# A change to a kernel

A Trainium2 kernel in raw Bass. Each change is traced through the code before it is run; then its result is given, and at the end why.

## The inputs

From the reference program:

~~~python
D_MODEL = 1024
BATCH = 1
SEQ = 256
DEPTH = 1
DEC_BATCH = 1
DEC_SEQ = 512
PAST_LEN = 128
D_MIX = D_MODEL
MLA_HEADS = 8
MLA_NOPE = 64
MLA_ROPE = 32
MLA_V = 64
Q_RANK = 256
KV_RANK = 128
DIFF_HEADS = 4
DIFF_HEAD_DIM = 64
DIFF_ROT = DIFF_HEAD_DIM // 4
ROPE_THETA = 500000.0
Q_BLOCK = 128
N_GROUPS = 4
EXPERTS_PER_GROUP = 8
N_EXPERTS = N_GROUPS * EXPERTS_PER_GROUP
TOP_K_IN_GROUP = 2
EXPERT_FF = 256
EPS = 1e-6
D_DIFF_QK = DIFF_HEADS * 2 * DIFF_HEAD_DIM
D_DIFF_V = DIFF_HEADS * 2 * DIFF_HEAD_DIM
SPLIT_POINTS = (Q_RANK, Q_RANK + KV_RANK, Q_RANK + KV_RANK + MLA_ROPE,
                Q_RANK + KV_RANK + MLA_ROPE + D_DIFF_QK,
                Q_RANK + KV_RANK + MLA_ROPE + 2 * D_DIFF_QK)
D_IN = Q_RANK + KV_RANK + MLA_ROPE + 2 * D_DIFF_QK + D_DIFF_V
kernel_name = "hybrid_mla_diffattn_hmoe_encoder"
_drawn_inputs = setup_inputs
def setup_inputs(seed: int = 0) -> dict:
    key = jax.random.key(seed)
    ks = jax.random.split(key, 24)
    L = DEPTH
    def w(k, shape, fan_in):
        return jax.random.normal(k, shape, jnp.float32) * (fan_in ** -0.5)
    def gain(k, shape):
        return 1.0 + 0.02 * jax.random.normal(k, shape, jnp.float32)
    return {
        "x_prompt": jax.random.normal(ks[0], (BATCH, SEQ, D_MODEL), jnp.float32),
        "x_sample": jax.random.normal(ks[1], (DEC_BATCH, DEC_SEQ, D_MODEL), jnp.float32),
        "attn_norm": gain(ks[2], (L, D_MODEL)),
        "w_in": w(ks[3], (L, D_MODEL, D_IN), D_MODEL),
        "q_norm": gain(ks[4], (L, Q_RANK)),
        "w_uq": w(ks[5], (L, Q_RANK, MLA_HEADS * (MLA_NOPE + MLA_ROPE)), Q_RANK),
        "kv_norm": gain(ks[6], (L, KV_RANK)),
        "w_ukv": w(ks[7], (L, KV_RANK, MLA_HEADS * (MLA_NOPE + MLA_V)), KV_RANK),
        "diff_lq1": 0.1 * jax.random.normal(ks[8], (L, DIFF_HEAD_DIM), jnp.float32),
        "diff_lk1": 0.1 * jax.random.normal(ks[9], (L, DIFF_HEAD_DIM), jnp.float32),
        "diff_lq2": 0.1 * jax.random.normal(ks[10], (L, DIFF_HEAD_DIM), jnp.float32),
        "diff_lk2": 0.1 * jax.random.normal(ks[11], (L, DIFF_HEAD_DIM), jnp.float32),
        "diff_subln": gain(ks[12], (L, 2 * DIFF_HEAD_DIM)),
        "w_out": w(ks[13], (L, D_MIX, D_MODEL), D_MIX),
        "ffn_norm": gain(ks[14], (L, D_MODEL)),
        "router_group": w(ks[15], (L, D_MODEL, N_GROUPS), D_MODEL),
        "router_group_bias": 0.01 * jax.random.normal(ks[16], (L, N_GROUPS), jnp.float32),
        "router_expert": w(ks[17], (L, D_MODEL, N_EXPERTS), D_MODEL),
        "router_expert_bias": 0.01 * jax.random.normal(ks[18], (L, N_EXPERTS), jnp.float32),
        "w_gate": w(ks[19], (L, N_EXPERTS, D_MODEL, EXPERT_FF), D_MODEL),
        "w_up": w(ks[20], (L, N_EXPERTS, D_MODEL, EXPERT_FF), D_MODEL),
        "w_down": w(ks[21], (L, N_EXPERTS, EXPERT_FF, D_MODEL), EXPERT_FF),
        "final_norm": gain(ks[22], (D_MODEL,)),
    }
def setup_inputs(seed=0):
    import zlib
    import numpy as np
    out = dict(_drawn_inputs(seed))
    spreads = {}
    factors = {'q_norm': 4.303,
     'kv_norm': 5.174,
     'diff_lk1': 39.951,
     'diff_lq2': 38.404,
     'router_group_bias': 38.384,
     'router_expert_bias': 16.583,
     'final_norm': 7.959,
     'diff_subln': 8.0,
     'ffn_norm': 6.256}
    for name, (base, spread) in spreads.items():
        noise = np.random.default_rng([zlib.crc32(name.encode()), seed]).standard_normal(out[name].shape)
        drawn = base * np.exp(spread * noise) if base else spread * noise
        out[name] = __import__('jax').numpy.asarray(drawn.astype(out[name].dtype))
    for name, factor in factors.items():
        out[name] = (out[name] * factor).astype(out[name].dtype)
    return out
~~~

## The kernel

This version passes the check below. Parts that the changes do not touch are left out, as marked.

~~~python
import math
from contextlib import ExitStack
import numpy as np
import concourse.bass as bass
from concourse import mybir
P = 128
D = 1024
S_PROMPT, S_SAMPLE = 256, 512
T = S_PROMPT + S_SAMPLE
NT = T // P
DC = D // P
Q_RANK, KV_RANK, ROPE = 256, 128, 32
# ... lines 13 to 20 left out
NE = NG * EPG
# ... lines 22 to 27 left out
SLOTS = 64
NBLK = T // SLOTS
RING = 6
NGRP = -(-NE // RING)
YBUF = 3
# ... lines 33 to 36 left out
for _n, _w in (("ident", P), ("upper", P), ("cos_m", 4 * 16), ("sin_m", 4 * 16), ("cos_d", 4 * 8),
# ... lines 38 to 43 left out
def constants():
# ... lines 45 to 48 left out
    put("ident", np.eye(P))
    put("upper", np.triu(np.ones((P, P)), 1))
    for rot, cn, sn in ((ROPE, "cos_m", "sin_m"), (ROT, "cos_d", "sin_d")):
        half = rot // 2
        inv = np.float32(THETA) ** (-np.arange(half, dtype=np.float32) / np.float32(half))
        ang = np.arange(S_SAMPLE, dtype=np.float32)[:, None] * inv.astype(np.float32)[None, :]
        put(cn, np.cos(ang).reshape(4, P, half).transpose(1, 0, 2))
        put(sn, np.sin(ang).reshape(4, P, half).transpose(1, 0, 2))
# ... lines 57 to 59 left out
    put("steps", SLOTS * np.arange(1, NBLK))
    put("pack", 16.0 ** np.arange(RING))
    put("eps", EPS)
    put("iota_slot", np.arange(P) % SLOTS)
# ... lines 64 to 66 left out
    put("y_off", 4 * T + np.arange(P)[:, None] // SLOTS)
# ... lines 68 to 79 left out
N_UNITS = len(UNITS)
# ... lines 81 to 98 left out
def build(nc, A):
# ... lines 100 to 107 left out
    with ExitStack() as ctx:
# ... lines 109 to 112 left out
        psum = ctx.enter_context(nc.psum_tensor("banks", [P, 8, 512], f32))
        def bank(b):
            return psum[:, b, :]
# ... lines 116 to 118 left out
            def take(self, words):
                a = self.at
                self.at += words
                assert self.at <= self.end, (self.at, self.end)
                return arena[:, a:a + words]
# ... lines 124 to 145 left out
        def is_last(g, s):
            return isinstance(g, int) and g * RING + s == NE - 1
# ... lines 148 to 154 left out
        ident = const("ident")
# ... lines 156 to 165 left out
        rs = k.take(NT)
# ... lines 167 to 180 left out
        rope_t = m.take(4 * P)
        kpe_t = m.take(4 * 16 + ROPE)
        junk = m.take(512).bitcast(bf16)
        junk_l = m.take(192).bitcast(bf16)
        lam_in = m.take(4 * DD)
        lam_t = m.take(DD)
        lam_s = m.take(4)
        m = Area(M0, WORDS)
        p_tok = [m.take(1024).rearrange("p (a n) -> p a n", a=2) for _ in range(3)]
        pT = [m.take(1024).rearrange("p (a k n) -> p a k n", a=2, k=4) for _ in range(2)]
        od = [m.take(512).rearrange("p (q n) -> p q n", q=4) for _ in range(2)]
        mx = m.take(8).rearrange("p (u a) -> p u a", a=2)
        nbias = m.take(8).rearrange("p (u a) -> p u a", a=2)
        l_sum = m.take(12).rearrange("p (u a) -> p u a", a=2)
        rl = m.take(12).rearrange("p (u a) -> p u a", a=2)
        cmix = m.take(2)
        so = m.take(8)
        ro = m.take(8)
        junk_o = m.take(64).bitcast(bf16)
        m = Area(M0, WORDS)
# ... lines 201 to 207 stand in the diff
        m1_all = m.take(NT * NE).rearrange("p (t e) -> p t e", t=NT)
        m2_all = m.take(NT * NE).rearrange("p (t e) -> p t e", t=NT)
        macc = m.take(NT * NE).rearrange("p (t e) -> p t e", t=NT)
        r_g = m.take(3 * NG)
        r_e = m.take(4 * NE)
        slot_f = m.take(2)
        rank_f = m.take(2)
# ... lines 215 to 221 stand in the diff
        pk = m.take(NGRP * RING)
        logit = m.take(NT * (NG + NE)).rearrange("p (t e) -> p t e", t=NT)
        m = Area(WORDS - DC * (NG + NE) - DC, WORDS)
        w_r = m.take(DC * (NG + NE)).rearrange("p (c n) -> p c n", c=DC)
        gain_cols = m.take(DC)
        packed_i = k.take(2 * NGRP).bitcast(i32)
        ids_sb = const_sb[:, CONST["upper"][0]:CONST["rev_g"][0]].bitcast(u32)[:, 0:NBLK * NE]
        m = Area(M0, WORDS)
        x_pair = [m.take(D) for _ in range(RING // 2 + 1)]
        x_rows = [x_pair[i // 2][(i % 2) * SLOTS:(i % 2 + 1) * SLOTS, :] for i in range(RING + 1)]
        x_eT = [m.take(DC * SLOTS).rearrange("p (c n) -> p c n", c=DC) for _ in range(3)]
        silu_t = m.take(P)
        h_tok = m.take(P)
        h_T = m.take(P)
        m = Area(W0 + SLOT_W, QKV0)
        y_sb = [m.take(512) for _ in range(YBUF + 1)]
        m = Area(QKV0, R0)
        y_rows = m.take(2 * NT * D).rearrange("p (i d) -> p i d", i=2 * NT)
        gain_fin = m.take(D)
        junk_e = m.take(512).bitcast(bf16)
# ... lines 242 to 253 left out
        dve_chain = sem("dve_chain")
# ... lines 255 to 299 left out
        h2_stored = [sem(f"h2_stored{i}") for i in range(2)]
# ... lines 301 to 310 left out
        select_ready = sem("select_ready")
        chosen_psum = sem("chosen_psum")
        chosen_rows = sem("chosen_rows")
# ... lines 314 to 326 left out
        id_ready = sem("id_ready")
        rows_in = [sem(f"rows_in{i}") for i in range(RING + 1)]
        xeT_psum = sem("xeT_psum")
# ... lines 330 to 368 left out
        def members(g):
            return range(min(RING, NE - g * RING)) if isinstance(g, int) else range(RING)
        def rsqrt(engine, link, scratch, dst, src, n, scale):
            x, hx, t = (scratch[:, i * 8:i * 8 + n] for i in range(3))
            link(engine.tensor_scalar(x, src, scale, EPS, ALU.mult, ALU.add))
            link(engine.tensor_scalar(dst.bitcast(i32), x.bitcast(i32), -0.5, float(MAGIC), ALU.mult, ALU.add))
            link(engine.tensor_scalar(hx, x, -0.5, None, ALU.mult))
            for step in range(3):
                link(engine.tensor_tensor(t, dst, dst, ALU.mult))
                link(engine.tensor_tensor(t, t, hx, ALU.mult))
                if engine is nc.gpsimd:
                    link(engine.tensor_scalar(t, t, 1.5, None, ALU.add))
                    last = engine.tensor_tensor(dst, t, dst, ALU.mult)
                else:
                    last = engine.scalar_tensor_tensor(dst, t, 1.5, dst, ALU.add, ALU.mult)
# ... lines 384 to 387 left out
        def _(sp):
            sp.dma_start(gain_in, A["attn_norm"].rearrange("o (p c) -> (o p) c", c=DC)).then_inc(gain_loaded, 16)
            sp.dma_start(xgT[:, 0, :, :], A["xT"][:, 0, :, :]).then_inc(xT_in[0], 16)
            for i, what in enumerate((win_in[0], win0_rest_in)):
                c = slice(i * DC // 2, (i + 1) * DC // 2)
# ... lines 393 to 416 left out
            sp.dma_start(ids_dram.rearrange("(b r e) o -> r b (e o)", b=NBLK, e=NE),
                         yids_sb[0:SLOTS, :].rearrange("r (b e) -> r b e", b=NBLK)).then_inc(ids_zeroed, 16)
# ... lines 419 to 421 left out
            def load_expert(g, s):
# ... lines 423 to 425 left out
                later = not isinstance(g, int) or g > 0 and not last
                def paced(what, slot, back):
                    if later:
                        turn = g + (slot - back) // RING + 1
                        sp.wait_ge(what[(slot - back) % RING], 16 * turn)
                        sp.sem_inc(waited, 1)
                if later:
                    sp.wait_ge(last_done, e - RING + 1)
                    sp.sem_inc(waited, 1)
# ... lines 435 to 459 left out
            sp.wait_ge(chosen_psum, 1)
            load_expert(NGRP - 1, members(NGRP - 1)[-1])
            sp.wait_ge(ids_scattered, 2 * NT * 16)
            for h in range(2):
                sp.dma_start(yids_sb[h * SLOTS:(h + 1) * SLOTS, NE:].rearrange("r (b e) -> r b e", e=NE),
# ... lines 465 to 487 left out
            for h in range(2):
                sp.wait_ge(final_ready, NT + h)
                half = slice(h * 512, (h + 1) * 512)
                sp.dma_start(out[:, half], y_rows[:, 2 * NT - 2, half]).then_inc(out_stored, 16)
            sp.wait_ge(out_stored, (NT + 1) * 16)
        @block.gpsimd
        def _(pool):
            chain = [0]
            def link(ins):
                chain[0] += 1
                ins.then_inc(pool_chain, 1)
                pool.wait_ge(pool_chain, chain[0])
            def rotary(x1, x2, cos, sin, t, shape):
# ... lines 501 to 506 left out
                chain[0] += 4
                pool.wait_ge(pool_chain, chain[0])
                link(pool.tensor_tensor(x1, a[0], a[1], ALU.subtract))
                return pool.tensor_tensor(x2, a[2], a[3], ALU.add)
            def angle(name, t, half):
                tt = t if t < 2 else t - 2
                return const(name)[:, tt * half:(tt + 1) * half].unsqueeze(1)
# ... lines 514 to 578 left out
            for t in range(NT):
                pool.wait_ge(h2_ready, t + 1)
                pool.dma_start(h2_dram[t * P:(t + 1) * P, :], h2[t % 2]).then_inc(h2_stored[t % 2], 16)
# ... lines 582 to 585 left out
            pool.wait_ge(h2_stored[0], 3 * 16)
            pool.wait_ge(h2_stored[1], 3 * 16)
            def await_count(what, count):
                pool.wait_ge(what, count)
                pool.sem_inc(waited, 1)
            def gather(i, ids, column, ready, count):
                pool.tensor_copy(id_cur[0:SLOTS, i:i + 1], ids[0:SLOTS, bass.ds(column, 1)]).then_inc(ready, 1)
                await_count(ready, count)
                pool.indirect_dma_start(x_rows[i], None, h2_dram,
                                        bass.IndirectOffsetOnAxis(ap=id_cur[0:SLOTS, i:i + 1], axis=0),
                                        bounds_check=T - 1, oob_is_err=False).then_inc(rows_in[i], 16)
            def scatter(i, column, ready, count):
                pool.tensor_copy(yid_cur[:, i:i + 1], yids_sb[:, bass.ds(column, 1)]).then_inc(ready, 1)
                await_count(ready, count)
                pool.indirect_dma_start(y_dram, bass.IndirectOffsetOnAxis(ap=yid_cur[:, i:i + 1], axis=0), y_sb[i],
                                        None, bounds_check=4 * T - 1, oob_is_err=False).then_inc(y_stored[i], 16)
            def gather_main(g, s):
                e = g * RING + s
                if not isinstance(g, int) or e >= RING:
                    await_count(xeT_psum, e - RING + 1)
                gather(s % RING, ids_main, e, id_ready, e + 1)
            EX, YX = RING, YBUF
            AHEAD, BEHIND = 4, YBUF + 1
            def store_last(words, s, e):
                n, before = extras(words, s)
                await_count(y_out, e + before + n + 2)
                scatter(s % YBUF, n * NE + e, yid_ready, e + 1)
            def store_part(words, s, e):
                n, before = extras(words, s)
                with pool.If(n > 0):
                    await_count(y_out, e + before + n + 1)
                    part = nc.s_assert_within(n - 1, 0, NBLK - 2, skip_runtime_bounds_check_because="0 < n < NBLK")
                    scatter(YX, part * NE + e, e_yid, before + n)
            def rows_group(g):
                words = load_counts(pool, g)
                if not isinstance(g, int) or g:
                    words_before = load_counts(pool, g - 1)
                for s in members(g):
                    e = g * RING + s
                    if s >= BEHIND:
                        store_last(words, s - BEHIND, e - BEHIND)
                    elif not isinstance(g, int) or g:
                        store_last(words_before, s - BEHIND + RING, e - BEHIND)
                    n, before = extras(words, s)
                    with pool.If(n > 0):
                        await_count(e_xeT_psum, before + 1)
                        gather(EX, ids_sb, NE + e, e_id, before + 1)
                    if not isinstance(g, int) or e + AHEAD < NE:
                        gather_main(g, s + AHEAD)
                    if s:
                        store_part(words, s - 1, e - 1)
                    elif not isinstance(g, int) or g:
                        store_part(words_before, RING - 1, e - 1)
                    with pool.If(n > 1):
                        with pool.Fori(0, n - 1) as j:
                            c = before + j + 1
                            await_count(e_xeT_psum, c + 1)
                            more = nc.s_assert_within(j, 0, NBLK - 3, skip_runtime_bounds_check_because="j + 1 < n < NBLK")
                            gather(EX, ids_sb, (more + 2) * NE + e, e_id, c + 1)
# ... lines 645 to 654 stand in the diff
            rows_group(0)
            with pool.Fori(1, NGRP - 2) as g:
                rows_group(g)
            rows_group(NGRP - 2)
            words, words_before = rows_group(NGRP - 1)
            store_part(words, members(NGRP - 1)[-1], NE - 1)
            for e in range(NE - BEHIND, NE):
                s = e - (NGRP - 1) * RING
                store_last(*((words, s) if s >= 0 else (words_before, s + RING)), e)
            for i in range(YBUF):
                pool.wait_ge(y_stored[i], len(range(i, NE, YBUF)) * 16)
            pool.sem_inc(all_stored, 1)
        @block.scalar
        def _(act):
            chain = [0]
            def link(ins):
                chain[0] += 1
                ins.then_inc(act_chain, 1)
                act.wait_ge(act_chain, chain[0])
            def square(t):
# ... lines 675 to 678 left out
            def proj_evac(mm):
# ... lines 680 to 687 left out
                elif g < 3:
# ... lines 689 to 695 left out
                act.activation(dst, src, ACT.Copy, scale=rs[:, t:t + 1]).then_inc(proj_out, 1)
# ... lines 697 to 704 left out
            def cT_evac(t):
# ... lines 706 to 708 left out
                for j in range(3):
                    gain = gain_q[:, j:j + 1] if j < 2 else gain_kv
                    last = act.activation(cT[t % 2][:, j * P:(j + 1) * P], bank(2)[:, j * P:(j + 1) * P],
                                          ACT.Copy, scale=gain)
                last.then_inc(cT_ready, 1)
            def q_evac(t):
# ... lines 715 to 719 left out
                act.activation(q_tok, both, ACT.Copy, scale=rs_c[:, 2 * t:2 * t + 1]).then_inc(q_out, 1)
            def kT_evac(t):
                act.wait_ge(qkT_psum, t + 1)
                act.activation(kT[0:QK, :, t * P:(t + 1) * P],
                               psum[0:QK, 5:7, :].rearrange("p b (h n) -> p (b h) n", n=P),
                               ACT.Copy).then_inc(kT_ready, 1)
# ... lines 726 to 747 left out
            for i in range(N_UNITS + 4):
# ... lines 749 to 759 left out
                if 0 <= u < N_UNITS and is_mla(u):
# ... lines 761 to 763 left out
                    act.activation(pT[u % 2][:, 1, 0:nt, :],
                                   bank(4 + tau % 2)[:, 0:nt * P].rearrange("p (k n) -> p k n", n=P),
                                   ACT.Copy).then_inc(pT_act, 1)
                u = i - 1
                if 0 <= u < N_UNITS and is_mla(u):
                    act.wait_ge(rl_ready, u + 1)
                    p = p_tok[u % 3][:, 1, 0:UNITS[u][1] * P]
                    act.activation(p, p, ACT.Copy, scale=rl[:, u % 6, 1:2]).then_inc(p1_normed, 1)
                u = i - 3
                if 0 <= u < N_UNITS:
# ... lines 774 to 776 left out
                    if is_mla(u):
                        act.activation(aT[:, j, (seq0 + qt) * P:(seq0 + qt + 1) * P], o, ACT.Copy).then_inc(o_mla, 1)
                    else:
# ... lines 780 to 782 left out
                        act.activation(od[b % 2][:, qt, :], o, ACT.Copy, scale=rl[:, u % 6, 0:1]).then_inc(o_diff, 1)
# ... lines 784 to 790 left out
            def ffn_rms(t):
                half = ss_c[:, 2 * t:2 * t + 1]
                link(act.activation(half, half, ACT.Identity, bias=const("eps"), scale=1.0 / D))
                act.activation(rs[:, t:t + 1], ss_c[:, 2 * t + 1:2 * t + 2], ACT.Sqrt, bias=half,
                               scale=1.0 / D).then_inc(rms2_ready, 1)
            def x2T_evac(t):
                act.wait_ge(x2T_psum, 2 * t + 1)
                if t:
                    act.wait_ge(logits, t)
                act.activation(x2T[:, 0:DC // 2, :], bank(4).rearrange("p (c n) -> p c n", n=P), ACT.Copy).then_inc(x2T_act, 1)
            def ffn_norm(t):
                act.wait_ge(norm_ready, t + 1)
                if t >= 2:
                    act.wait_ge(h2_stored[t % 2], 16 * (t // 2))
                act.activation(h2[t % 2].rearrange("n (c p) -> n c p", c=DC), x_tok[:, t, :].rearrange("n (p c) -> n c p", c=DC),
                               ACT.Copy, scale=rs[:, t:t + 1]).then_inc(h2_ready, 1)
            act.wait_ge(odT_ready, 8)
            for t in range(NT):
                ffn_square(t, 0)
                if t == NT - 1:
                    x2T_evac(t)
                ffn_square(t, 1)
                ffn_rms(t)
# ... lines 814 to 823 stand in the diff
            def silu(k):
                act.wait_ge(gu_done, k + 1)
                act.activation(silu_t, bank(1)[:, 0:P], ACT.Silu).then_inc(silu_done, 1)
            def y_last(g, s):
                e = g * RING + s
                act.wait_ge(last_done, e + 1)
                if not isinstance(g, int) or e >= YBUF:
                    act.wait_ge(y_stored[s % YBUF], (g * (RING // YBUF) + s // YBUF) * 16)
                act.activation(y_sb[s % YBUF], bank(4), ACT.Copy).then_inc(y_out, 1)
            def y_part(c):
                with act.If(c > 0):
                    act.wait_ge(y_stored[YBUF], 16 * c)
                    act.sem_inc(waited, 1)
                act.wait_ge(part_done, c + 1)
                act.activation(y_sb[YBUF], bank(4), ACT.Copy).then_inc(y_out, 1)
            def act_group(g):
                words = load_counts(act, g)
                for s in members(g):
                    e = g * RING + s
                    n, before = extras(words, s)
                    silu(e + before)
                    if not isinstance(g, int) or e >= 1:
# ... lines 846 to 851 left out
            act.sem_inc(y_out, 1)
# ... lines 853 to 858 left out
            with act.If(before + n > 0):
                act.wait_ge(y_stored[YBUF], 16 * (before + n))
                act.sem_inc(waited, 1)
            act.sem_inc(all_stored, 1)
            act.activation(rs[:, NT - 1:NT], const("eps"), ACT.Sqrt, bias=const("eps"), scale=1.0).then_inc(act_chain, 1)
            chain[0] += 1
            act.wait_ge(act_chain, chain[0])
            for t in range(NT):
                act.wait_ge(y_added, t + 1)
                link(act.activation(junk_e, x_fin[:, t, :], ACT.Square, accum_out=ss[:, t:t + 1]))
                act.activation(rs[:, t:t + 1], ss[:, t:t + 1], ACT.Sqrt, bias=const("eps"), scale=1.0 / D).then_inc(rms_ready, 1)
        @block.vector
        def _(dve):
            chain = [0]
            def link(ins):
                chain[0] += 1
                ins.then_inc(dve_chain, 1)
                dve.wait_ge(dve_chain, chain[0])
# ... lines 877 to 894 left out
            def norm_x(t):
                dve.wait_ge(ss_ready, t + 1)
                rsqrt(dve, link, nw, rs[:, t:t + 1], ss[:, t:t + 1], 1, 1.0 / D).then_inc(rs_ready, 1)
# ... lines 898 to 903 left out
            for i in range(25):
                if i == 8:
# ... lines 906 to 910 left out
                    dve.sem_inc(lam_ready, 1)
# ... lines 912 to 942 left out
            for i in range(N_UNITS + O_LAG + 1):
                if i < N_UNITS:
                    u = i
                    nt = UNITS[u][1]
                    for a in range(2):
# ... lines 948 to 950 left out
                        dve.reduce_max(mx[:, u % 4, a:a + 1], bank(2 * (u % 2) + a)[:, 0:nt * P], X_).then_inc(dve_chain, 1)
                        chain[0] += 1
                    dve.wait_ge(dve_chain, chain[0])
# ... lines 954 to 956 left out
                if 0 <= u < N_UNITS:
# ... lines 958 to 966 left out
                    else:
                        link(dve.scalar_tensor_tensor(cmix[:, 0:1], l_sum[:, u % 6, 0:1], neglam, rl[:, u % 6, 1:2], ALU.mult, ALU.mult))
                        p = p_tok[u % 3]
                        dve.scalar_tensor_tensor(p[:, 0, 0:nt * P], p[:, 1, 0:nt * P], cmix[:, 0:1], p[:, 0, 0:nt * P],
                                                 ALU.mult, ALU.add).then_inc(p_mixed, 1)
# ... lines 972 to 993 left out
            gain_eT = gain_rows.unsqueeze(2).to_broadcast([P, DC, SLOTS])
            def residual(t, h):
                dve.wait_ge(oproj, 2 * t + h + 1)
                x = x_tok[:, t, h * 512:(h + 1) * 512]
                dve.tensor_tensor(x, x, bank(2 * (t % 2) + h), ALU.add).then_inc(x2_ready, 1)
# ... lines 999 to 1003 left out
            def norm(t):
                dve.wait_ge(rms2_ready, t + 1)
                dve.reciprocal(rs[:, t:t + 1], rs[:, t:t + 1]).then_inc(norm_ready, 1)
# ... lines 1007 to 1010 left out
            def route(t):
# ... lines 1012 to 1014 left out
                link(dve.scalar_tensor_tensor(logit[:, t, :], bank(logit_bank(t))[:, 0:NG + NE], rs[:, t:t + 1], bias_r,
                                              ALU.mult, ALU.add))
# ... lines 1017 to 1023 left out
                link(dve.tensor_tensor(masked.rearrange("p (g e) -> p g e", g=NG), el.rearrange("p (g e) -> p g e", g=NG),
                                       far.unsqueeze(2).to_broadcast([P, NG, EPG]), ALU.add))
# ... lines 1026 to 1029 left out
                link(dve.scalar_tensor_tensor(second, m1_all[:, t, :], -3e38, masked, ALU.mult, ALU.add))
# ... lines 1031 to 1034 left out
            def total(t):
                if t == 0:
                    dve.tensor_tensor(macc[:, t, :], m1_all[:, t, :], m2_all[:, t, :], ALU.add).then_inc(masks, 1)
                else:
                    link(dve.tensor_tensor(macc[:, t, :], macc[:, t - 1, :], m1_all[:, t, :], ALU.add))
                    dve.tensor_tensor(macc[:, t, :], macc[:, t, :], m2_all[:, t, :], ALU.add).then_inc(masks, 1)
                dve.wait_ge(masks, 3 * t + 3)
            def place(t):
                if t:
                    dve.wait_ge(id_psum, t)
                for i, mask in enumerate((m1_all, m2_all)):
                    dve.tensor_scalar(slot_of[:, i, 0, :], mask[:, t, :], const("pair_off")[:, 2 * t + i:2 * t + i + 1], None, ALU.mult)
                    dve.tensor_scalar(slot_of[:, i, 1, :], mask[:, t, :], const("tok_off")[:, t:t + 1], None, ALU.mult)
                dve.wait_ge(ranks, t + 1)
                rank = bank(6)[:, P:P + NE]
                for i, mask in enumerate((m1_all, m2_all)):
                    dve.tensor_tensor_reduce(r_e[:, i * NE:(i + 1) * NE], rank, mask[:, t, :], 1.0, 0.0, ALU.mult, ALU.add,
                                             rank_f[:, i:i + 1]).then_inc(dve_chain, 1)
                    chain[0] += 1
                dve.wait_ge(dve_chain, chain[0])
                for i in range(2):
                    dve.tensor_scalar(onehot[:, i, :], const("iota_slot"), rank_f[:, i:i + 1], None,
# ... lines 1057 to 1073 stand in the diff
                                             ALU.add, slot_f[:, i:i + 1]).then_inc(dve_chain, 1)
                    chain[0] += 1
                dve.wait_ge(dve_chain, chain[0])
                dve.scalar_tensor_tensor(slot_u[:, 2 * t:2 * t + 2], rank_f, float(NE), slot_f, ALU.mult,
                                         ALU.add).then_inc(slots_ready, 1)
                dve.wait_ge(slots_ready, t + 1)
            residual(0, 0)
            residual(0, 1)
            for t in range(NT):
                x2T_evac(t)
                norm(t)
                route(t)
                if t < NT - 1:
                    total(t)
                    residual(t + 1, 0)
                place(t)
                choose(t)
                if t < NT - 1:
                    slots(t)
                    residual(t + 1, 1)
            dve.wait_ge(id_psum, NT)
# ... lines 1095 to 1104 stand in the diff
            dve.wait_ge(counts_psum, 1)
            link(dve.tensor_copy(cnt[0:1, :], bank(2)[0:1, 0:NE]))
            link(dve.memset(extra[0:1, :], 0.0))
            ov = over[0:1, :].rearrange("o (e k) -> o e k", e=NE)
            link(dve.tensor_tensor(ov, cnt[0:1, :].unsqueeze(2).to_broadcast([1, NE, NBLK - 1]),
                                   const("steps")[0:1, :].unsqueeze(1).to_broadcast([1, NE, NBLK - 1]), ALU.is_gt))
            link(dve.reduce_sum(extra[0:1, 0:NE], ov, X_))
            by_group = extra[0:1, :].rearrange("o (g s) -> o g s", s=RING)
            pk3 = pk[0:1, :].rearrange("o (g s) -> o g s", s=RING)
            link(dve.tensor_tensor(pk3, by_group, const("pack")[0:1, :].unsqueeze(1).to_broadcast([1, NGRP, RING]), ALU.mult))
            link(dve.reduce_sum(r_e[0:1, 0:NGRP], pk3, X_))
            link(dve.reduce_sum(r_e[0:1, 16:16 + NGRP], by_group, X_))
            bg = over[0:1, 0:NGRP * NGRP].rearrange("o (g h) -> o g h", g=NGRP)
            link(dve.tensor_tensor(bg, const("before_g")[0:1, :].rearrange("o (g h) -> o g h", g=NGRP),
                                   r_e[0:1, 16:16 + NGRP].unsqueeze(1).to_broadcast([1, NGRP, NGRP]), ALU.mult))
            link(dve.reduce_sum(r_e[0:1, NGRP:2 * NGRP], bg, X_))
            link(dve.tensor_copy(packed_i[0:1, :], r_e[0:1, 0:2 * NGRP]))
            dve.sem_inc(counts_ready, 1)
            def ids_further():
                rest = slice(NE, NBLK * NE)
                dve.wait_ge(ids_loaded, 32)
                dve.tensor_scalar(ids_sb[0:SLOTS, rest], yids_sb[0:SLOTS, rest], 1, None, ALU.logical_shift_right).then_inc(dve_chain, 1)
                chain[0] += 1
                dve.wait_ge(dve_chain, chain[0])
                dve.tensor_scalar(yids_sb[:, rest], yids_sb[:, rest], 2.0, const("map_rows")[:, 1:2], ALU.mult,
                                  ALU.add).then_inc(ids_ready, 1)
# ... lines 1131 to 1134 left out
            def gate_values():
# ... lines 1136 to 1139 left out
                link(dve.scalar_tensor_tensor(nw[:, 0:NT], second, 1.0, nw[:, 0:NT], ALU.add, ALU.mult))
# ... lines 1141 to 1151 left out
            def dve_group(g):
                words = load_counts(dve, g)
                for s in members(g):
# ... lines 1155 to 1158 left out
                    if isinstance(g, int) and e == 0:
                        ids_further()
                    if not isinstance(g, int) or e + 1 < NE:
                        dve.wait_ge(xeT_psum, e + 2)
# ... lines 1163 to 1174 left out
            def combine(t):
                dve.wait_ge(yrows_in[t], 16)
                x = x_fin[:, t, :]
                link(dve.scalar_tensor_tensor(x, y_rows[:, 2 * t, :], gates[:, 2 * t:2 * t + 1], x, ALU.mult, ALU.add))
                if t == 0:
                    dve.wait_ge(y1_in, 16)
                dve.scalar_tensor_tensor(x, y_rows[:, 2 * t + 1, :], gates[:, 2 * t + 1:2 * t + 2], x, ALU.mult,
                                         ALU.add).then_inc(y_added, 1)
            def final(t):
                dve.wait_ge(rms_ready, t + 1)
                link(dve.reciprocal(rs[:, t:t + 1], rs[:, t:t + 1]))
                for half in ([slice(0, D)] if t < NT - 1 else [slice(0, 512), slice(512, D)]):
                    dve.scalar_tensor_tensor(y_rows[:, 2 * t, half], x_fin[:, t, half], rs[:, t:t + 1], gain_fin[:, half],
# ... lines 1188 to 1196 left out
        def _(pe):
            def proj(mm, half):
                g, t = divmod(mm, 6)
                if half == 0:
# ... lines 1201 to 1204 left out
                elif mm == 0:
                    pe.wait_ge(win0_rest_in, 16)
                w = group_w(g)
                for c in range(4 * half, 4 * half + 4):
                    last = nc.tensor.matmul(bank(mm % 2)[:, 0:GROUP_COLS[g]], xgT[:, t, c, :], w[:, c, :],
                                            start=(c == 0), stop=(c == DC - 1))
                if half == 1:
                    last.then_inc(proj_done, 1)
            def latent_transpose(t):
# ... lines 1214 to 1218 left out
                for j in range(3):
                    last = nc.tensor.transpose(bank(2)[:, j * P:(j + 1) * P], c_tok[t % 3][:, j * P:(j + 1) * P], ident)
# ... lines 1221 to 1235 left out
            def head_transpose(t):
# ... lines 1237 to 1239 left out
                for b, src in ((3, q_tok), (5, k_tok)):
                    for h in range(HEADS):
                        last = nc.tensor.transpose(bank(b + h // 4)[0:QK, (h % 4) * P:(h % 4 + 1) * P],
                                                   src[:, h * QK:(h + 1) * QK], ident)
                last.then_inc(qkT_psum, 1)
            def diff_transpose(mm):
# ... lines 1246 to 1249 left out
                for h in range(DH):
                    last = nc.tensor.transpose(bank(7)[:, h * P:(h + 1) * P], qk_tok[mm % 2][:, h * P:(h + 1) * P], ident)
# ... lines 1252 to 1265 left out
            def score(u):
                seq0, nt, kind, j, qt = UNITS[u]
                tok = slice((seq0 + qt) * P, (seq0 + qt + 1) * P)
                keys = slice(seq0 * P, (seq0 + nt) * P)
# ... lines 1270 to 1275 left out
                else:
                    for k in range(nt // 2):
                        cols = slice(k * 2 * P, (k + 1) * 2 * P)
                        here = slice((seq0 + 2 * k) * P, (seq0 + 2 * k + 2) * P)
                        for a in range(2):
                            rows = slice(a * DD, (a + 1) * DD)
# ... lines 1282 to 1285 left out
            def wait_bank_read(tau):
                if tau >= 2:
# ... lines 1288 to 1290 left out
                    elif a:
# ... lines 1292 to 1294 left out
            def transpose_p(u):
# ... lines 1296 to 1301 left out
                for a in range(2 if is_mla(u) else 1):
                    tau = TURN[("p", u, a)]
                    wait_bank_read(tau)
                    for kt in range(nt):
                        last = nc.tensor.transpose(bank(4 + tau % 2)[:, kt * P:(kt + 1) * P],
                                                   p_tok[u % 3][:, a, kt * P:(kt + 1) * P], ident)
# ... lines 1308 to 1329 left out
            def transpose_o(u):
# ... lines 1331 to 1334 left out
                for qt in range(nt):
                    last = nc.tensor.transpose(bank(4 + tau % 2)[:, qt * P:(qt + 1) * P], od[b % 2][:, qt, :], ident)
# ... lines 1337 to 1358 left out
            for i in range(N_UNITS + O_LAG + 1):
# ... lines 1360 to 1368 left out
                if i in (N_UNITS + 1, N_UNITS + 3):
                    half = (i - N_UNITS) // 2
                    out_part(0, range(half * DC, (half + 1) * DC))
            def x2_transpose(t, h):
# ... lines 1373 to 1375 left out
                for c in range(DC // 2):
                    at = (h * DC // 2 + c) * P
                    last = nc.tensor.transpose(bank(4 + h)[:, c * P:(c + 1) * P], x_tok[:, t, at:at + P], ident)
# ... lines 1379 to 1387 left out
                    last = nc.tensor.matmul(bank(logit_bank(t))[:, 0:NG + NE], x2T[:, c, :], w_r[:, c, :],
                                            start=(c == 0), stop=(c == DC - 1))
                if h == 1:
                    last.then_inc(logits, 1)
            def rank(t):
                out = bank(6)[:, P:P + NE]
                if t < NT - 1:
                    pe.wait_ge(masks, 3 * t + 1)
                if t:
                    pe.wait_ge(onehot_ready, 2 * t)
                    pe.wait_ge(masks, 3 * t)
                    nc.tensor.matmul(out, ones, macc[:, t - 1, :], start=True, stop=False)
                pe.wait_ge(masks, 3 * t + 1)
                nc.tensor.matmul(out, const("upper"), m1_all[:, t, :], start=(t == 0), stop=False)
                pe.wait_ge(masks, 3 * t + 2)
                nc.tensor.matmul(out, const("upper"), m2_all[:, t, :], start=False, stop=True).then_inc(ranks, 1)
            def place(t):
                table = bank(7)[:, 0:2 * NE]
                pe.wait_ge(onehot_ready, 2 * t + 2)
                for i in range(2):
                    last = nc.tensor.matmul(table, onehot[:, i, :], slot_of[:, i, :, :].rearrange("p w e -> p (w e)"),
# ... lines 1409 to 1417 stand in the diff
            for t in range(1, NT):
                out_part(t, range(0, 3))
                if t >= 2:
                    place(t - 2)
                x2_transpose(t - 1, 0)
                x2_transpose(t - 1, 1)
                out_part(t, range(3, 6))
                router(t - 1, 0)
                router(t - 1, 1)
                out_part(t, range(6, 13))
                rank(t - 1)
                out_part(t, range(13, 16))
            x2_transpose(NT - 1, 0)
            place(NT - 2)
# ... lines 1432 to 1440 stand in the diff
            nc.tensor.matmul(counts, ones, m2_all[:, NT - 1, :], start=False, stop=True).then_inc(counts_psum, 1)
            place(NT - 1)
            choose(NT - 1).then_inc(chosen_psum, 1)
            def rows_transpose(b, i, chunks):
                for c in chunks:
                    half = slice((i % 2) * SLOTS, (i % 2 + 1) * SLOTS)
                    last = nc.tensor.transpose(bank(b)[:, c * SLOTS:(c + 1) * SLOTS],
                                               x_rows[i][:, c * P:(c + 1) * P], ident[half, half])
                return last
            def gate_up(b, i, w):
                w = w[:, 0:4096].rearrange("p (g c n) -> p g c n", g=2, c=DC)
                for c in range(DC):
                    for h in range(2):
                        last = nc.tensor.matmul(bank(b)[h * SLOTS:(h + 1) * SLOTS, 0:2 * P].rearrange("p (g n) -> p g n", g=2),
                                                x_eT[i][:, c, :], w[:, :, c, h * P:(h + 1) * P],
                                                start=(c == 0), stop=(c == DC - 1))
                return last
            def down(w, h):
                w = w[:, 4096:6144].rearrange("p (j n) -> p j n", j=2)
                for j in range(2):
                    last = nc.tensor.matmul(bank(4)[h * SLOTS:(h + 1) * SLOTS, :], h_T[:, j * SLOTS:(j + 1) * SLOTS],
                                            w[:, j, h * 512:(h + 1) * 512], start=(j == 0), stop=(j == 1))
                return last
            def await_count(what, count):
# ... lines 1465 to 1471 stand in the diff
                rows_transpose(6, RING, range(DC)).then_inc(e_xeT_psum, 1)
            def down_before(k, g, s, done):
                pe.wait_ge(hT_ready, k)
                pe.wait_ge(y_out, k)
                down(weights(g, s % RING), 0)
                down(weights(g, s % RING), 1).then_inc(done, 1)
            def h_transpose(k):
                pe.wait_ge(h_ready, k + 1)
                nc.tensor.transpose(bank(3)[:, 0:P], h_tok, ident).then_inc(hT_psum, 1)
            def down_weights(g, s):
                if not is_last(g, s):
                    await_count(down_loaded[s % RING], 16 * (g + s // RING + 1))
            def pe_group(g):
                first = isinstance(g, int) and g == 0
                if not first:
                    words = load_counts(pe, g)
                for s in members(g):
                    e = g * RING + s
                    if is_last(g, s):
                        pe.wait_ge(last_loaded, 48)
                    else:
                        pe.wait_ge(gate_loaded[s], 16 * (g + 1))
# ... lines 1494 to 1505 stand in the diff
                        down_weights(g, s - 1)
                        down_before(k, g, s - 1, last_done)
                    h_transpose(k)
                    with pe.If(n > 0):
                        down_weights(g, s)
                        with pe.Fori(0, n) as j:
                            transpose_further(before + j)
                            pe.wait_ge(hT_ready, k + j + 1)
                            pe.wait_ge(y_out, k + j + 1)
                            down(weights(g, s), 0)
                            pe.wait_ge(e_xeT, before + j + 1)
                            gate_up(1, 2, weights(g, s)).then_inc(gu_done, 1)
                            down(weights(g, s), 1).then_inc(part_done, 1)
# ... lines 1519 to 1526 stand in the diff
            words = pe_group(NGRP - 1)
            s = members(NGRP - 1)[-1]
            n, before = extras(words, s)
            down_before(NE + before + n, NGRP - 1, s, last_done)
WEIGHTS = ["attn_norm", "w_in", "w_uq", "w_ukv", "diff_lq1", "diff_lk1", "diff_lq2",
           "diff_lk2", "w_out", "ffn_norm", "w_gate", "w_up", "w_down", "final_norm"]
def kernel(**inputs):
    import concourse.bacc as _bacc
    from concourse.bass_utils import run_bass_kernel_spmd as _run
    nc = _bacc.Bacc("TRN2", target_bir_lowering=False, num_devices=1)
    x = np.concatenate([np.asarray(inputs["x_prompt"])[0], np.asarray(inputs["x_sample"])[0]], axis=0)
    arrays = {
        "x": np.ascontiguousarray(x),
        "xT": np.ascontiguousarray(x.reshape(NT, P, P, DC).transpose(2, 0, 3, 1)),
        "consts": constants(),
        "pairid": np.ascontiguousarray(np.arange(2 * T, dtype=np.uint32).reshape(NT, P, 2).transpose(1, 0, 2).reshape(P, 2 * NT)),
    }
    arrays["gains"] = np.ascontiguousarray(np.concatenate(
        [np.asarray(inputs[n]).reshape(-1, P) for n in ("q_norm", "kv_norm", "diff_subln")], axis=0).T)
    router = np.concatenate([np.asarray(inputs[n])[0] for n in ("router_group", "router_expert")], axis=1)
# ... lines 1547 to 1559 left out
~~~

## The check

Each version is built for the chip and then run in the instruction-level simulator with its race detector on. The run must end, and the outputs must be finite and agree with the reference within bounds. A version can fail by a data race, a semaphore race, a deadlock, NaN or inf, wrong values, a read of memory that it has not written, or a refusal by the build. The simulator fills memory that was never written with NaN and refuses most reads of bytes that still belong to an earlier tile.

## Change 1, to the kernel above

~~~diff
--- before.py
+++ after.py
@@ -201,7 +201,8 @@
         x2T = m.take(D).rearrange("p (c n) -> p c n", c=DC)
         h2 = [m.take(D) for _ in range(2)]
         onehot = m.take(2 * P).rearrange("p (i n) -> p i n", i=2)
-        select = m.take(NT * 2 * SLOTS).rearrange("p (t e n) -> p t e n", t=NT, e=2)
+        select = m.take(NT * SLOTS).rearrange("p (t n) -> p t n", t=NT)
+        x_sel = m.take(512)
         junk_c = m.take(256).bitcast(bf16)
         slot_of = m.take(4 * NE).rearrange("p (i w e) -> p i w e", i=2, w=2)
         ones = m.take(P)
@@ -215,7 +216,7 @@
         bias_r = m.take(NG + NE)
         top = m.take(1)
         max_g, max_1, max_2 = (m.take(NT) for _ in range(3))
-        share = m.take(4).rearrange("p (i e) -> p i e", i=2)
+        share = m.take(2)
         cnt = m.take(NE)
         over = m.take(NE * (NBLK - 1))
         extra = m.take(NGRP * RING)
@@ -645,10 +646,10 @@
                             await_count(y_out, e + c + 1)
                             scatter(YX, more * NE + e, e_yid, c)
                 return words, words_before if not isinstance(g, int) or g else None
-            pool.sem_inc(id_ready, 2)
-            gather_main(0, 2)
+            pool.sem_inc(id_ready, 1)
+            gather_main(0, 1)
             note_pairs(NT - 1)
-            for s in range(3, AHEAD):
+            for s in range(2, AHEAD):
                 gather_main(0, s)
             pool.wait_ge(counts_ready, 1)
             pool.wait_ge(ids_ready, 3)
@@ -814,10 +815,8 @@
                 if t < NT - 1:
                     x2T_evac(t)
                 ffn_norm(t)
-            act.wait_ge(h2_stored[0], (NT // 2) * 16)
             act.wait_ge(chosen_psum, 1)
-            act.activation(x_pair[0].rearrange("n (c p) -> n c p", c=DC)[:, :, 0:SLOTS], bank(4).rearrange("n (p c) -> n c p", c=DC),
-                           ACT.Copy).then_inc(chosen_rows, 1)
+            act.activation(x_sel, bank(4), ACT.Copy).then_inc(chosen_rows, 1)
             act.wait_ge(gates_in, 1)
             act.activation(gate_in, gate_in, ACT.Exp).then_inc(gates_exp, 1)
             act.wait_ge(counts_ready, 1)
@@ -1057,17 +1056,13 @@
                                       ALU.is_equal).then_inc(onehot_ready, 1)
             def choose(t):
                 for i, mask in enumerate((m1_all, m2_all)):
-                    dve.tensor_scalar(share[:, i, :], mask[:, t, 0:2], rs[:, t:t + 1], None, ALU.mult).then_inc(dve_chain, 1)
+                    dve.tensor_scalar(share[:, i:i + 1], mask[:, t, 0:1], rs[:, t:t + 1], None, ALU.mult).then_inc(dve_chain, 1)
                     chain[0] += 1
                 dve.wait_ge(dve_chain, chain[0])
                 dve.wait_ge(onehot_ready, 2 * t + 2)
-                for e in range(2):
-                    dve.tensor_scalar(select[:, t, e, :], onehot[:, 0, 0:SLOTS], share[:, 0, e:e + 1], None, ALU.mult).then_inc(dve_chain, 1)
-                    chain[0] += 1
-                dve.wait_ge(dve_chain, chain[0])
-                for e in range(2):
-                    dve.scalar_tensor_tensor(select[:, t, e, :], onehot[:, 1, 0:SLOTS], share[:, 1, e:e + 1], select[:, t, e, :],
-                                             ALU.mult, ALU.add).then_inc(select_ready, 1)
+                link(dve.tensor_scalar(select[:, t, :], onehot[:, 0, 0:SLOTS], share[:, 0:1], None, ALU.mult))
+                dve.scalar_tensor_tensor(select[:, t, :], onehot[:, 1, 0:SLOTS], share[:, 1:2], select[:, t, :],
+                                         ALU.mult, ALU.add).then_inc(select_ready, 1)
             def slots(t):
                 for i, mask in enumerate((m1_all, m2_all)):
                     dve.tensor_tensor_reduce(r_e[:, i * NE:(i + 1) * NE], const("iota_e"), mask[:, t, :], 1.0, 0.0, ALU.mult,
@@ -1095,10 +1090,6 @@
             table = bank(7)[:, 0:2 * NE]
             dve.tensor_scalar(ids_main, table[:, NE:2 * NE], float(T), None, ALU.add).then_inc(ids_ready, 1)
             dve.tensor_scalar(yids_sb[:, 0:NE], table[:, 0:NE], 2.0, const("y_off"), ALU.mult, ALU.add).then_inc(ids_ready, 1)
-            dve.wait_ge(h2_stored[0], (NT // 2) * 16)
-            dve.wait_ge(chosen_psum, 1)
-            dve.tensor_copy(x_pair[0].rearrange("n (c p) -> n c p", c=DC)[:, :, SLOTS:P],
-                            bank(5).rearrange("n (p c) -> n c p", c=DC)).then_inc(chosen_rows, 1)
             slots(NT - 1)
             dve.wait_ge(xeT_psum, 1)
             dve.tensor_tensor(x_eT[0], bank(0).rearrange("p (c n) -> p c n", c=DC), gain_eT, ALU.mult).then_inc(xeT_ready, 1)
@@ -1409,9 +1400,9 @@
                                             start=(t == 0 and i == 0), stop=(t == NT - 1 and i == 1))
                 last.then_inc(id_psum, 1)
             def choose(t):
-                pe.wait_ge(select_ready, 2 * t + 2)
+                pe.wait_ge(select_ready, t + 1)
                 for h in range(2):
-                    last = nc.tensor.matmul(bank(4 + h), select[:, t, :, :].rearrange("p e n -> p (e n)"),
+                    last = nc.tensor.matmul(bank(4)[h * SLOTS:(h + 1) * SLOTS, :], select[:, t, :],
                                             x_tok[:, t, h * 512:(h + 1) * 512], start=(t == 0), stop=(t == NT - 1))
                 return last
             pe.wait_ge(ones_ready, 1)
@@ -1432,9 +1423,11 @@
             x2_transpose(NT - 1, 1)
             router(NT - 1, 0)
             router(NT - 1, 1)
-            for t in range(NT - 1):
+            for t in range(3):
                 choose(t)
             rank(NT - 1)
+            choose(3)
+            choose(4)
             counts = bank(2)[:, 0:NE]
             nc.tensor.matmul(counts, ones, macc[:, NT - 2, :], start=True, stop=False)
             nc.tensor.matmul(counts, ones, m1_all[:, NT - 1, :], start=False, stop=False)
@@ -1465,7 +1458,7 @@
                 pe.wait_ge(what, count)
                 pe.sem_inc(waited, 1)
             def transpose_rows(g, s):
-                await_count(rows_in[s % RING], 16 * (g + s // RING + (s % RING >= 2)))
+                await_count(rows_in[s % RING], 16 * (g + s // RING + (s % RING >= 1)))
                 rows_transpose(0, s % RING, range(DC)).then_inc(xeT_psum, 1)
             def transpose_further(c):
                 await_count(rows_in[RING], 16 * (c + 1))
@@ -1494,12 +1487,11 @@
                         pe.wait_ge(up_loaded[s], 16 * (g + 1))
                     pe.wait_ge(xeT_ready, e + 1)
                     gate_up(1, s % 2, weights(g, s)).then_inc(gu_done, 1)
+                    if not isinstance(g, int) or e + 1 < NE:
+                        transpose_rows(g, s + 1)
                     if first and s == 0:
-                        rows_transpose(0, 1, range(DC)).then_inc(xeT_psum, 1)
                         pe.wait_ge(counts_ready, 1)
                         words = load_counts(pe, g)
-                    elif not isinstance(g, int) or e + 1 < NE:
-                        transpose_rows(g, s + 1)
                     n, before = extras(words, s)
                     k = e + before
                     if not isinstance(g, int) or e:
@@ -1519,8 +1511,14 @@
                             h_transpose(k + j + 1)
                 return words
             pe.sem_inc(e_xeT_psum, 1)
-            pe.wait_ge(chosen_rows, 2)
-            rows_transpose(0, 0, range(DC)).then_inc(xeT_psum, 1)
+            pe.wait_ge(chosen_rows, 1)
+            x_sel_c = x_sel.rearrange("n (p c) -> n c p", c=DC)
+            for c in range(DC):
+                for h in range(2):
+                    half = slice(h * SLOTS, (h + 1) * SLOTS)
+                    last = nc.tensor.matmul(bank(0)[half, c * SLOTS:(c + 1) * SLOTS], x_sel_c[half, c, :], ident[half, half],
+                                            start=True, stop=True)
+            last.then_inc(xeT_psum, 1)
             pe_group(0)
             with pe.Fori(1, NGRP - 1) as g:
                 pe_group(g)
~~~

### Trace

1. The hunks in order.
- `select` becomes `[NT, SLOTS]` (768 to 384 words) and `x_sel` (512 words) is new; everything behind them in that area moves.
- `share` shrinks from 4 to 2 words.
- Pool: `id_ready` is seeded with 1, and `gather_main(0, 1)` is new.
- ACT: the `h2_stored[0]` wait goes, and the copy becomes bank 4 into `x_sel`.
- DVE `choose`: one expert, one `select_ready` increment per t.
- DVE: the bank 5 copy and its two waits go.
- PE `choose`: waits t+1, both halves go into bank 4, and its calls are reordered around `rank(NT - 1)`.
- PE `transpose_rows`: `>= 2` becomes `>= 1`.
- PE `pe_group`: `transpose_rows(g, s + 1)` now comes before `counts_ready`.
- PE start: `chosen_rows` 1, then 16 matmuls from `x_sel` into bank 0.

2. Offsets from M0 in words, new version: x2T 0-1024, h2 1024-3072, onehot 3072-3328, select 3328-3712, x_sel 3712-4224, junk_c 4224-4480, slot_of 4480-4608, ones 4608-4736, m1_all to 4928, m2_all to 5120, macc to 5312, r_g to 5324, r_e to 5452, slot_f and rank_f to 5456, bias_r to 5492, top and max to 5511, share to 5513, cnt to 5545, over (32*11=352) to 5897, extra to 5933, pk to 5969, logit to 6185. The old end was 6059. The attention area reaches 6144+8+8+12+12+2+8+8+64 = 6266, so `Area.take` does not assert. `w_r` starts at WORDS-296; WORDS and M0 are left out, so logit against `w_r` cannot be computed. The overshoot is 126 words, and the end stays below the attention area's end.

3. Does the shift hit the attention area? ones, m1_all and m2_all stay inside pT[1] (4096-5120), and bias_r stays inside od[0] (5120-5632), as before the shift. logit[5] (6149-6185) now lies on mx, nbias, l_sum, rl and one word of cmix. It is written in DVE `route(5)`, after `rms2_ready` 6. ACT gives that only after `act.wait_ge(odT_ready, 8)`, behind its uses of rl and nbias in program order. Closed.

4. Does the shift hit the expert area? x_pair[0..3] is 0-4096, x_eT[0] 4096-4608, x_eT[1] 4608-5120, x_eT[2] 5120-5632, silu_t to 5760, h_tok to 5888, h_T to 6016.
- x_sel overlaps x_eT[0] in 4096-4224. DVE writes x_eT[0] after `dve.wait_ge(xeT_psum, 1)`, attached to the last matmul reading x_sel. Matmuls complete in program order, as the Trainium skill's TensorE page on matmul and the clock gate says. Closed.
- ones, m1_all and m2_all lie on x_eT[1], written after `xeT_psum` 2, behind the counts matmuls and DVE's `slots(NT - 1)`.
- silu_t, h_tok and h_T lie on over, extra, pk and logit. ACT passes `gates_in` and `counts_ready` before silu, and DVE's last reads precede one or the other. Closed.

5. x_rows[6] (rows 0-63, 3072-4096) overlaps onehot, select and x_sel. PE seeds `e_xeT_psum` before reading x_sel, so can Pool's first extra gather overwrite x_sel early? Pool first passes `pool.wait_ge(ids_ready, 3)`. The third increment comes from `ids_further()` in the DVE group, behind DVE's wait for `xeT_psum` 1. That covers the x_sel reads and the choose matmuls. Closed, although DVE no longer waits on `chosen_psum`.

6. x_rows[1] is x_pair[0] rows 64-127, lying on x2T. Can the new gather land while `router(5)` reads x2T? The copy in `gather` reads `ids_main`, which DVE writes after `dve.wait_ge(id_psum, NT)`. `place(5)` posts that increment behind `router(NT - 1, 1)` in PE order. So a Pool wait on the first `ids_ready` also covers x2T. That wait is not in the printed lines; the old `gather_main(0, 2)` read the same `ids_main` at this point, and lines 582-585 are left out. h2_dram is complete after both `3 * 16` waits.

7. Empty slots of expert 1: the bound `T - 1` skips them, leaving old x2T values. x2T was fully written on all partitions and is finite; identity transposes keep slots apart. The unwanted y rows take the same scatter path as before. No NaN source.

8. `id_ready`: seed 1, e=1 gives 2 and waits 2, e=2 waits 3, e=3 waits 4; e=31 waits 32. `rows_in`: e=1 awaits 16*(0+0+1)=16, its first gather. s=6 in group 0 awaits 16*(0+1+0)=16 on rows_in[0], the gather of e=6. g=1, s=1 awaits 32, the gather of e=7. In the last group e=31 (g=5, s=1) awaits 96: the gathers of e=1, 7, 13, 19, 25, 31 are six. Reuse: the gather of e=7 awaits `xeT_psum` 2, the transpose of expert 1. All agree.

9. `choose` on DVE: both share writes are waited through dve_chain, the first select write is linked, and the second bears `select_ready`. PE waits 1 to 6, six increments. choose(3) and choose(4) need DVE work before `x2T_evac(5)`; choose(5) needs `place(5)` on DVE, hence `ranks` 6 from `rank(NT - 1)`, which is already issued. No cycle.

10. Bank 4: choose writes partitions 0-63 and 64-127 in interleaved groups. Starting a group clears bits only in the quadrants written, by the Trainium skill's PSUM page, so the h=1 start leaves h=0 alone. Rank uses bank 6, counts bank 2, place bank 7. The earlier x2T content of bank 4 was consumed before the router's products. ACT reads bank 4 after `chosen_psum`, and `down` writes it only after PE passed `chosen_rows` 1. Closed.

11. Layout: x_sel row 64h+n holds columns 512h..512h+511 of slot n. In `"n (p c) -> n c p"` with c=8, p runs 0-63, so element (c, p) is column (64h+p)*8+c. The product with `ident[half, half]` puts it on partition 64h+p, column c*64+n of bank 0. The old path stored column p*8+c at c*128+p and transposed it to partition p. Same result; all of bank 0 is written. K=64, M=64, partitions 0 or 64 are legal tile positions, and the stationary step of 8 is along the free dimension.

12. h=0 uses array rows 0-63 and h=1 rows 64-127, both into bank 0. Is this a collision? The PSUM page quotes a warning that different row tiles may not access one bank at the same time, yet the measured error is per bank and quadrant, and the outputs here occupy different quadrants. Some doubt remains, since the quoted wording is stricter.

13. Removed waits: `h2_stored[0]` guarded ACT and DVE writes to x_pair[0], which no longer happen; nothing else they write lies on h2. `chosen_psum` on DVE guarded bank 5, which is unused there now. `slots(NT - 1)` simply runs earlier.

14. New dependence: PE `transpose_rows(0, 1)` waits for the gather of expert 1. That needs `id_psum` NT, `ids_main` and h2_stored, all from PE work already issued; `note_pairs(NT - 1)` stands after that gather. Bank 0 is free because `pe.wait_ge(xeT_ready, e + 1)` precedes it. No deadlock.

15. No fault found. The riskiest new access is x_sel beneath x_rows[6] and x_eT[0], closed by `xeT_psum` 1 and `ids_ready` 3. What remains is the row-tile pair in bank 0, the unseen `w_r` boundary and the unseen Pool wait. The forecast is a pass.

Verdict before the run: it passes the check (chance of passing: 80 in 100).

### Result

The version passed the check.

## Why change 1 passed

A near version failed with a data race:

~~~text
PsumBankConflict: PSUM bank conflict (core 0): Activation READ(banks) and the earlier DVE READ(banks) both use PSUM bank 4, partitions 0-31, and nothing orders them: the earlier instruction is DVE instruction #750 and engine Activation is only synchronized with DVE instructions through #747.
Prior Instruction I-7244 : DVE TensorCopy wait:S[chosen_psum]>=1 out=[dt.float32@arena_set+50444:[[53200, 128], [1, 256]]] in=[dt.float32@banks_set+2304:[[4096, 128], [1, 256]]]  update:S[chosen_rows]++1
[cut]
~~~

From that version to this one:

~~~diff
--- before.py
+++ after.py
@@ -817,5 +817,5 @@
                 ffn_norm(t)
             act.wait_ge(chosen_psum, 1)
-            act.activation(x_sel[:, 0:256], bank(4)[:, 0:256], ACT.Copy).then_inc(chosen_rows, 1)
+            act.activation(x_sel, bank(4), ACT.Copy).then_inc(chosen_rows, 1)
             act.wait_ge(gates_in, 1)
             act.activation(gate_in, gate_in, ACT.Exp).then_inc(gates_exp, 1)
@@ -1091,6 +1091,4 @@
             dve.tensor_scalar(ids_main, table[:, NE:2 * NE], float(T), None, ALU.add).then_inc(ids_ready, 1)
             dve.tensor_scalar(yids_sb[:, 0:NE], table[:, 0:NE], 2.0, const("y_off"), ALU.mult, ALU.add).then_inc(ids_ready, 1)
-            dve.wait_ge(chosen_psum, 1)
-            dve.tensor_copy(x_sel[:, 256:512], bank(4)[:, 256:512]).then_inc(chosen_rows, 1)
             slots(NT - 1)
             dve.wait_ge(xeT_psum, 1)
@@ -1514,5 +1512,5 @@
                 return words
             pe.sem_inc(e_xeT_psum, 1)
-            pe.wait_ge(chosen_rows, 2)
+            pe.wait_ge(chosen_rows, 1)
             x_sel_c = x_sel.rearrange("n (p c) -> n c p", c=DC)
             for c in range(DC):
~~~

The place most likely to break was the read-out of bank 4. Before the change, ACT read `bank(4)` and DVE read `bank(5)`, two banks. The change puts both halves of `choose` into `bank(4)`, at partitions 0-63 and 64-127. `act.activation(x_sel, bank(4), ACT.Copy)` now takes the whole bank on one engine. DVE's copy is gone, and `pe.wait_ge(chosen_rows, 1)` expects that single increment.

The near version split the read by columns: ACT took `bank(4)[:, 0:256]`, DVE took `bank(4)[:, 256:512]`. Both waited only for `chosen_psum`, and nothing ordered one after the other. The message names the DVE TensorCopy I-7244, whose input is `banks_set+2304`, that is 4*512+256. It reports a conflict with an Activation read in bank 4, partitions 0-31. The Activation instruction is not named; likely it is the `x_sel[:, 0:256]` copy.

The deciding rule is in the message and on the PSUM page: two engines may not access one bank and quadrant unordered, even for two reads of disjoint columns.

The later writers stay ordered. PE writes bank 4 in `down` only after `chosen_rows`. DVE writes `x_eT[0]` over part of `x_sel` only after `xeT_psum` 1, which the last matmul reading `x_sel` raises.

The trace in hindsight. The forecast was right. Step 10 came nearest to deciding it: ACT reads bank 4 after `chosen_psum`, and `down` follows `chosen_rows` 1. Step 13 records that DVE's copy is gone. Neither states that a second reader of bank 4 would conflict, and step 15 ranked `x_sel` as the riskiest access instead.

Step 13 gives a false reason for one removed wait. It ties the `h2_stored[0]` wait on ACT and DVE to `x_pair[0]` lying on h2. `x_pair[0]` is words 0-1024, which is `x2T`; h2 starts at 1024 in both versions. The wait therefore protected no overlap of `x_pair[0]` with h2, and its removal is harmless for that reason. The conclusions of the other steps hold. The recount agrees: area ends 6185 and 6059, 126 words apart; attention end 6266; `rows_in[1]` at 96 after six gathers.

Steps 2 and 6 left open the `w_r` boundary and Pool's wait before `gather_main(0, 1)`; the pass shows no conflict there in the simulator. Step 10's claim about earlier x2T content rests partly on left-out lines. Step 12's doubt, two row tiles writing bank 0 in different quadrants, stays open for the chip: not run.

To carry over. When a change moves results from two PSUM banks into one, check which engines evacuate that bank: reads of disjoint columns by ACT and DVE in the same quadrants still need an order, or one engine must do both.
